# A change to a kernel

A Trainium2 kernel in raw Bass. Each change is traced through the code before it is run; then its result is given, and at the end why.

## The inputs

From the reference program:

~~~python
D_MODEL = 1024
BATCH = 1
SEQ = 256
DEPTH = 1
CHUNK = 64
Q_BLOCK = 128
DA_HEADS = 8
DA_HEAD_DIM = 64
SB_HEADS = 16
SB_HEAD_DIM = 64
DA_QK = DA_HEADS * DA_HEAD_DIM
DA_V = DA_HEADS * 2 * DA_HEAD_DIM
SB_W = SB_HEADS * SB_HEAD_DIM
IN_SIZES = (DA_QK, DA_QK, DA_QK, DA_QK, DA_V, SB_W, SB_W, SB_W, D_MODEL, D_MODEL)
IN_COLS = sum(IN_SIZES)
N_EXPERTS = 32
TOP_K = 4
D_EXPERT = D_MODEL
SWIGLU_LIMIT = 7.0
SWIGLU_ALPHA = 1.702
EXPERT_BLOCK = 256
EPS = 1e-6
kernel_name = "hybrid_diffattn_stickbreak_moe_adaln"
_drawn_inputs = setup_inputs
def setup_inputs(seed: int = 0) -> dict:
    key = jax.random.key(seed)
    ks = jax.random.split(key, 24)
    f32 = jnp.float32
    D, E, F = D_MODEL, N_EXPERTS, D_EXPERT
    nrm = lambda k, shape, s: jax.random.normal(k, shape, f32) * s
    return {
        "x": nrm(ks[0], (BATCH, SEQ, D), 1.0),
        "c": nrm(ks[1], (BATCH, D), 1.0),
        "w_ada": nrm(ks[2], (DEPTH, D, 6 * D), 0.5 * D ** -0.5),
        "b_ada": nrm(ks[3], (DEPTH, 6 * D), 0.02),
        "norm1_g": 1.0 + nrm(ks[4], (DEPTH, D), 0.02),
        "w_in": nrm(ks[5], (DEPTH, D, IN_COLS), D ** -0.5),
        "lam_q1": nrm(ks[6], (DEPTH, DA_HEAD_DIM), 0.1),
        "lam_k1": nrm(ks[7], (DEPTH, DA_HEAD_DIM), 0.1),
        "lam_q2": nrm(ks[8], (DEPTH, DA_HEAD_DIM), 0.1),
        "lam_k2": nrm(ks[9], (DEPTH, DA_HEAD_DIM), 0.1),
        "subln_g": 1.0 + nrm(ks[10], (DEPTH, 2 * DA_HEAD_DIM), 0.02),
        "w_pa": nrm(ks[11], (DEPTH, DA_V, D), DA_V ** -0.5),
        "w_pb": nrm(ks[12], (DEPTH, SB_W, D), SB_W ** -0.5),
        "w_o": nrm(ks[13], (DEPTH, D, D), D ** -0.5),
        "norm2_g": 1.0 + nrm(ks[14], (DEPTH, D), 0.02),
        "router_w": nrm(ks[15], (DEPTH, D, E), D ** -0.5),
        "router_b": nrm(ks[16], (DEPTH, E), 0.01),
        "w_gu": nrm(ks[17], (DEPTH, E, D, 2 * F), D ** -0.5),
        "b_gu": nrm(ks[18], (DEPTH, E, 2 * F), 0.02),
        "w_down": nrm(ks[19], (DEPTH, E, F, D), F ** -0.5),
        "b_down": nrm(ks[20], (DEPTH, E, D), 0.02),
        "final_g": 1.0 + nrm(ks[21], (D,), 0.02),
    }
def setup_inputs(seed=0):
    import zlib
    import numpy as np
    out = dict(_drawn_inputs(seed))
    spreads = {}
    factors = {'norm1_g': 3.512,
     'lam_q1': 4.032,
     'lam_k2': 8.0,
     'subln_g': 10.862,
     'b_gu': 8.0,
     'b_down': 34.804,
     'final_g': 20.578,
     'norm2_g': 3.26,
     'router_b': 4.493}
    for name, (base, spread) in spreads.items():
        noise = np.random.default_rng([zlib.crc32(name.encode()), seed]).standard_normal(out[name].shape)
        drawn = base * np.exp(spread * noise) if base else spread * noise
        out[name] = __import__('jax').numpy.asarray(drawn.astype(out[name].dtype))
    for name, factor in factors.items():
        out[name] = (out[name] * factor).astype(out[name].dtype)
    return out
~~~

## The kernel

This version passes the check below. Parts that the changes do not touch are left out, as marked.

~~~python
import math
from contextlib import ExitStack
import concourse.bass as bass
import numpy as np
from concourse import mybir
F32 = mybir.dt.float32
I32 = mybir.dt.int32
ALU = mybir.AluOpType
ACT = mybir.ActivationFunctionType
AX = mybir.AxisListType
P = 128
D = 1024
T = 256
KT = D // P
TT = T // P
DH = 64
DAH, SBH = 8, 16
CHUNKMASK = 64
NE, TOPK = 32, 4
# ... lines 20 to 25 left out
ADA_COLS = 2048
# ... lines 27 to 33 left out
CAP = 64
FCAP = 32
FURTHER_BLOCKS = (T - CAP) // FCAP
# ... lines 37 to 40 left out
class Order:
    def __init__(self, engine, sem):
        self.engine, self.sem, self.base, self.steps = engine, sem, 0, 0
    def then(self, instruction):
        instruction.then_inc(self.sem, 1)
        self.steps += 1
        self.engine.wait_ge(self.sem, self.base + self.steps)
    def start_at(self, base):
        self.base, self.steps = base, 0
def build(nc, x, c, w_ada, b_ada, norm1_g, w_in, lam_q1, lam_k1, lam_q2, lam_k2, subln_g, w_pa, w_pb, w_o,
          norm2_g, router_w, router_b, w_gu, b_gu, w_down, b_down, final_g, out):
    ctx = ExitStack()
    with ctx:
        def sb(name, shape, dt=F32):
            return ctx.enter_context(nc.sbuf_tensor(name, shape, dt))
        def sem(name):
            return ctx.enter_context(nc.semaphore(name))
        gu_ring = sb("gu_ring", [P, 16, 2048])
        down_ring = sb("down_ring", [P, 4, 2048])
# ... lines 60 to 71 left out
        xres = sb("xres", [P, TT, D])
        xn = sb("xn", [P, TT, D])
        scratch = sb("scratch", [P, 5120])
        at = [0]
        def part(n):
# ... lines 77 to 79 left out
        da_s = part(4 * 384).rearrange("p (b m n) -> p b m n", b=2, m=2)
        sb_t = part(2 * 384).rearrange("p (b n) -> p b n", b=2)
# ... lines 82 to 84 left out
        sb_l = part(3 * 384).rearrange("p (b n) -> p b n", b=3)
        sb_a = part(3 * 384).rearrange("p (b n) -> p b n", b=3)
        dist = part(384)
# ... lines 88 to 92 left out
        xT = part(512).rearrange("p (j a s) -> p j a s", j=4, a=2)
        g_sb = part(512).rearrange("p (j a s) -> p j a s", j=4, a=2)
        sig = part(512).rearrange("p (j a s) -> p j a s", j=4, a=2)
        u_sb = part(512).rearrange("p (j a s) -> p j a s", j=4, a=2)
        act_sb = part(512).rearrange("p (j a s) -> p j a s", j=4, a=2)
        x_raw, g_raw, u_raw, y_sb, g2b = part(512), part(512), part(512), part(512), part(512)
        lg, r_a, r_b = (scratch[:, 3072 + 64 * n:3136 + 64 * n].rearrange("p (t e) -> p t e", t=TT)
# ... lines 100 to 111 stand in the diff
        neg_ones, neg_tri = back[:, 0:P], back[:, P:2 * P]
        vec = sb("vec", [P, R_END])
        bgu = sb("bgu", [P, NE, 16])
        mod = sb("mod", [P, 48])
        a1 = sb("a1", [P, KT])
        a2 = sb("a2", [P, KT])
        lam = sb("lam", [P, 4])
        nsub = sb("nsub", [P, 1])
        stat = sb("stat", [P, 8])
        smax = sb("smax", [P, 2, 4])
        ssum = sb("ssum", [P, 2, 4])
        srec = sb("srec", [P, 2, 4])
        osq = sb("osq", [P, 16])
        rw_sb = sb("rw_sb", [P, KT, NE])
        rb_sb = sb("rb_sb", [1, NE])
        shift = sb("shift", [P, NE])
        top8 = sb("top8", [P, TT, 8])
        r1 = sb("r1", [P, TT, NE + 1])
        sel = sb("sel", [P, TT, NE])
# ... lines 131 to 137 stand in the diff
        vt_pairs = xn[0:12, 1, 0:2 * P]
        fgb = xn[:, 0, :]
        bgu_rows = gu_ring[:, 11, 0:512]
        bank = [ctx.enter_context(nc.psum_tensor(f"bank{n}", [P, 512], F32)) for n in range(8)]
        slot_in = [sem(f"slot_in{n}") for n in range(16)]
# ... lines 143 to 217 left out
        passes_ready = sem("passes_ready")
# ... lines 219 to 223 left out
        xraw_ready = sem("xraw_ready")
        takenT_done = sem("takenT_done")
        xTe_ready = sem("xTe_ready")
# ... lines 227 to 232 left out
        act_ready = sem("act_ready")
        back_done = sem("back_done")
        back_ready = sem("back_ready")
# ... lines 236 to 238 left out
        f_onehot = sem("f_onehot")
        f_gated = sem("f_gated")
        f_taken = sem("f_taken")
        f_xraw = sem("f_xraw")
        f_takenT = sem("f_takenT")
        f_xT_ready = sem("f_xT_ready")
        f_gu_done = sem("f_gu_done")
# ... lines 246 to 251 left out
        f_act = sem("f_act")
# ... lines 253 to 255 left out
        f_added = sem("f_added")
        f_own = sem("f_own")
        f_mark = sem("f_mark")
# ... lines 259 to 266 left out
        def wait_group(eng, group, h):
            chunk = 2 * group + h
            eng.wait_ge(slot_in[group_slots(group)[h]], (chunk // 8 + 1) * 16)
        USES = [7] * 4 + [8] * 4 + [0] * 8
# ... lines 271 to 283 stand in the diff
            return 28 + 2 * n
        def turn_pa(half):
            return 36 + half + (2 if half >= 2 else 0)
# ... lines 287 to 292 left out
        def _(sp):
            def load_gu(expert, half, j):
                first = 8 * half + 2 * j
                sp.dma_start(gu_ring[:, first:first + 2, :].rearrange("p r n -> p (r n)"),
                             w_gu[0, bass.ds(expert, 1), j * 2 * P:(j + 1) * 2 * P, :]
                             .rearrange("a (p r) n -> p (a r n)", r=2)).then_inc(slot_in[first], 16)
            def load_down(expert, a):
                sp.dma_start(down_ring[:, 2 * a:2 * a + 2, :].rearrange("p s n -> p (s n)"),
                             w_down[0, bass.ds(expert, 1), a * 4 * P:(a + 1) * 4 * P, :]
                             .rearrange("a (p r) n -> p (a r n)", r=4)).then_inc(down_in[a], 16)
            def load_group_chunk(n, h):
                w, g = GROUPS[n]
                slot = group_slots(n)[h]
                sp.dma_start(group_chunk(n, h), weights[w][0, h * 512:(h + 1) * 512, g * CW:(g + 1) * CW]
                             .rearrange("(k p) n -> p k n", p=P)).then_inc(slot_in[slot], 16)
            weights = {"in": w_in, "pa": w_pa, "pb": w_pb, "o": w_o}
            for a in range(2):
                for kt in range(KT):
                    if (a, kt) == (0, 2):
                        for rows_, src in ((slice(R_C, R_N1), c[0, :].rearrange("(r f) -> r f", f=P)),
# ... lines 313 to 316 left out
                            sp.dma_start(xn[rows_, 0, 0:P], src).then_inc(small_in, 16)
                    sp.dma_start(ada_chunk(kt, a), w_ada[0, kt * P:(kt + 1) * P, 0:ADA_COLS]
# ... lines 319 to 321 left out
            for n, (w, g) in enumerate(GROUPS):
                if n < 2:
                    continue
                if n == len(GROUPS) - 1:
                    sp.wait_ge(sbpv_done, SBH)
                    for half in range(2):
                        sp.dma_start(y_sb[64 * half:64 * half + NE, :], b_down[0, :, half * 512:(half + 1) * 512]
# ... lines 329 to 332 left out
                if n >= 4:
                    former = GROUPS[n - 4]
                    if former[0] == "ada":
                        sp.wait_ge(ada_read, 2 * (former[1] - 4) + 2)
                    else:
                        sp.wait_ge(filled, 2 * FILL[former] + 2)
                if n == 4:
                    sp.dma_start(bgu_rows, b_gu[0, :, :].rearrange("e (x f) -> (e x) f", f=4 * P)).then_inc(bgu_in, 16)
                    sp.dma_start(rw_sb[:].rearrange("p (j r) e -> p j (r e)", r=2),
                                 router_w[0, :, :].rearrange("(j p r) e -> p j (r e)", p=P, r=2)).then_inc(router_in, 16)
                    sp.dma_start(rb_sb[:], router_b[0:1, :]).then_inc(router_in, 16)
                for h in range(2):
                    slot = group_slots(n)[h]
                    if w == "ada":
                        kt, cols = 2 * (g % 4) + h, slice(g // 4 * ADA_COLS, (g // 4 + 1) * ADA_COLS)
                        sp.dma_start(gu_ring[:, slot, :], w_ada[0, kt * P:(kt + 1) * P, cols]).then_inc(slot_in[slot], 16)
                    else:
                        load_group_chunk(n, h)
            for j in range(4):
                if j == 2:
                    sp.wait_ge(merged_ready, 4)
                    for pair in (2, 3):
                        load_gu(1, 1, pair)
                if j < 3:
                    sp.wait_ge(filled, 2 * (len(FILL) - 3 + j))
                else:
                    sp.wait_ge(mixed_done, 4)
                load_gu(0, 0, j)
            sp.wait_ge(x1_ready, 4)
# ... lines 362 to 374 stand in the diff
                load_item_gu(n * 2 + 1, 1)
                load_item_down(n * 2)
# ... lines 377 to 381 left out
            with sp.Fori(TOGETHER // 2 + 1, PAIRS) as n:
# ... lines 383 to 385 left out
            sp.wait_ge(taken_done, NE + 1)
            sp.dma_start(fgb, final_g.partition_broadcast(P)).then_inc(fg_in, 16)
            for tt in range(TT):
                sp.wait_ge(out_ready, tt + 1)
                sp.dma_start(out[0, tt * P:(tt + 1) * P, :], xres[:, tt, :]).then_inc(out_done, 16)
            sp.wait_ge(out_done, 16 * TT)
        @block.gpsimd
        def _(pool):
            own = Order(pool, pool_own)
            def tri(m, fill, keep_when, base, step, channel):
                return nc.gpsimd.affine_select(out=m, in_=m, compare_op=keep_when, fill=fill, base=base,
                                               pattern=[[step, P]], channel_multiplier=channel)
            nc.gpsimd.memset(ones[:], 1.0).then_inc(consts, 1)
            own.then(nc.gpsimd.memset(ident[:], 0.0))
            tri(ident[:], 1.0, ALU.not_equal, 0, -1, 1).then_inc(consts, 1)
            nc.gpsimd.iota(dist[:, 0:128], pattern=[[-1, 128]], base=0, channel_multiplier=1,
                           allow_small_or_imprecise_dtypes=True).then_inc(consts, 1)
            nc.gpsimd.iota(dist[:, 128:384], pattern=[[-1, 256]], base=P, channel_multiplier=1,
# ... lines 404 to 410 stand in the diff
            tri(neg_tri, 0.0, ALU.is_ge, 0, -1, 1).then_inc(consts, 1)
            own.then(nc.gpsimd.memset(before[:], 1.0))
            tri(before[:], 0.0, ALU.is_gt, 0, 1, -1).then_inc(consts, 1)
            def causal(m):
                v = m.rearrange("p (a n) -> p a n", a=3)[:, 0:3:2, :]
                return nc.gpsimd.affine_select(out=v, in_=v, compare_op=ALU.is_gt, fill=0.0, base=0,
                                               pattern=[[0, 2], [1, P]], channel_multiplier=-1)
# ... lines 418 to 425 left out
        def _(act):
            own = Order(act, act_own)
            A = nc.scalar.activation
            for row, a, b in ((R_LQ, lam_q1, lam_q2), (R_LK, lam_k1, lam_k2)):
                act.dma_start(xn[row:row + 1, 0, 0:DH], a[0:1, :]).then_inc(small_in, 16)
                act.dma_start(xn[row:row + 1, 0, DH:P], b[0:1, :]).then_inc(small_in, 16)
# ... lines 432 to 434 left out
            act.dma_start(xres[:, :, :], x[0, :, :].rearrange("(t p) n -> p t n", p=P)).then_inc(x_in, 16)
            nc.scalar.preload_act_table(ACT.Sqrt)
            act.wait_ge(x_in, 16)
            for tt in range(TT):
                A(hT[:, 4 * tt:4 * tt + 4, :], xres[:, tt, :].rearrange("p (k t) -> p k t", k=4), ACT.Square,
                  accum_out=stat[:, tt:tt + 1]).then_inc(sq_done, 1)
            act.wait_ge(ms_ready, 1)
            A(stat[:, 4:6], stat[:, 2:4], ACT.Sqrt).then_inc(root_ready, 1)
            act.wait_ge(lam_done, 1)
            for n in range(2):
                A(lam[:, n:n + 1], bank[(7, 4)[n]][:, 256:257], ACT.Exp).then_inc(lam_exp, 1)
            def copy_rows(part_):
                act.wait_ge(ada_summed, part_)
                A(rows[part_], bank[5][:, :], ACT.Copy).then_inc(rows_ready, 1)
            act.wait_ge(ada_first, 1)
            A(rows[0][:, 0:T], bank[5][:, 0:T], ACT.Copy).then_inc(rows_ready, 1)
# ... lines 451 to 456 left out
            def empty(g, h, turn):
# ... lines 458 to 468 left out
                A(dst, src, ACT.Copy, scale=scale).then_inc(emptied, 1)
            def differential(s):
# ... lines 471 to 479 left out
                if s >= 3:
# ... lines 481 to 484 left out
                    A(da_wT[:, h % 2, :], bank[6][:, 0:384], ACT.Copy).then_inc(wT_ready, 1)
# ... lines 486 to 495 left out
            A(osq[:], osq[:], ACT.Sqrt).then_inc(root_ready, 1)
            nc.scalar.preload_act_table_set("natural_log_exp_and_others")
            def weigh(h):
# ... lines 499 to 501 left out
                A(sb_a[:, h % 3, :], bank[2 + h % 4][:, 0:384], ACT.Exp).then_inc(sbw_ready, 1)
            def log_part(h):
                act.wait_ge(absz_ready, h + 1)
                own.then(A(sb_t[:, h % 2, :], sb_t[:, h % 2, :], ACT.Exp))
                A(sb_t[:, h % 2, :], sb_t[:, h % 2, :], ACT.Ln, bias=1.0).then_inc(ln_ready, 1)
            for s in range(24):
# ... lines 508 to 515 left out
                if s in (7, 9, 11, 13):
                    n = (s - 7) // 2
                    act.wait_ge(oaT_done, n + 1)
                    A(oaT[:, 2 * n:2 * n + 2, :].rearrange("p k t -> p (k t)"), bank[turn_oaT(n) % 2][:, :], ACT.Copy,
                      scale=nsub[:, 0:1]).then_inc(emptied, 1)
                if s == 19:
                    for n in range(2):
                        act.wait_ge(g1b_done, n + 1)
                        A(g1b[:, n * 512:(n + 1) * 512], bank[turn_g1b(n) % 2][:, :], ACT.Copy).then_inc(emptied, 1)
# ... lines 525 to 530 left out
                if s == SBH + 2:
                    act.wait_ge(emptied, EMPTIED_HT + turn_gate(7) + 1)
                    for i in range(2):
                        A(gateT[:, i, :, :], gateT[:, i, :, :], ACT.Sigmoid).then_inc(sigmoid_ready, 1)
            act.wait_ge(g2b_done, 1)
            A(g2b, bank[TURN_G2B % 2][:, :], ACT.Copy).then_inc(emptied, 1)
            for tt in range(TT):
                act.wait_ge(xT_done, 5 + 2 * tt)
                A(x1T[:, 0:4, tt * P:(tt + 1) * P], bank[(2, 0)[tt]][:, :].rearrange("p (k t) -> p k t", k=4), ACT.Copy
                  ).then_inc(x1T_low, 1)
                act.wait_ge(x1_ready, 2 * tt + 2)
                A(xn[:, tt, :], xres[:, tt, :], ACT.Square, accum_out=stat[:, tt:tt + 1]).then_inc(sq_done, 1)
                act.wait_ge(ms_ready, 3 + tt)
                A(stat[:, 4 + tt:5 + tt], stat[:, 2 + tt:3 + tt], ACT.Sqrt).then_inc(root_ready, 1)
            for tt in range(TT):
                act.wait_ge(top_ready, tt + 1)
                A(r_b[:, tt, :], lg[:, tt, :], ACT.Exp, bias=small[:, tt:tt + 1]).then_inc(gexp_ready, 1)
            def copy_back(item):
                act.wait_ge(back_done, item + 2)
                A(back[:], bank[5][:, 0:T], ACT.Copy).then_inc(back_ready, 1)
# ... lines 551 to 554 left out
            def in_blocks(columns):
                return columns.rearrange("s (j p) -> s j p", p=P)
            def copy_taken(item):
# ... lines 558 to 563 stand in the diff
                A(sig, g_sb, ACT.Sigmoid, scale=ALPHA).then_inc(sig_ready, 1)
                act.wait_ge(gu_used, item * 8 + 8)
# ... lines 566 to 577 stand in the diff
            copy_taken(0)
            copy_back(-1)
# ... lines 580 to 586 stand in the diff
                act.wait_ge(given_added, NE * 4 + 2 * tt + 2)
                A(xn[:, 1, :] if tt else scratch[:, 0:D], xres[:, tt, :], ACT.Square, accum_out=stat[:, tt:tt + 1]
                  ).then_inc(sq_done, 1)
                act.wait_ge(ms_ready, 5 + tt)
                A(stat[:, 4 + tt:5 + tt], stat[:, 2 + tt:3 + tt], ACT.Sqrt).then_inc(root_ready, 1)
        @block.vector
        def _(dve):
            own = Order(dve, dve_own)
            V = nc.vector
            def root_mean(n, tiles_done):
                dve.wait_ge(sq_done, 2 * tiles_done)
                V.tensor_scalar(stat[:, 2:4], stat[:, 0:2], 1.0 / D, EPS, ALU.mult, ALU.add).then_inc(ms_ready, 1)
# ... lines 599 to 610 left out
            V.tensor_copy(c_cols, vec[:, R_C:R_C + KT].unsqueeze(2).to_broadcast([P, KT, 32])).then_inc(vec_ready, 1)
# ... lines 612 to 614 left out
            for tt in range(TT):
                V.tensor_scalar(xn[:, tt, :], xres[:, tt, :], stat[:, 6 + tt:7 + tt], None, ALU.mult
# ... lines 617 to 619 left out
            own.then(V.tensor_scalar(lam[:, 2:3], lam[:, 2:3], -LAM_INIT, None, ALU.add))
# ... lines 621 to 624 left out
            def first_norm(a):
# ... lines 626 to 628 left out
                own.then(V.tensor_tensor(of(mod[:, 0:16]), of(bank[7][:, 0:16]), of(vec[:, R_ADA:R_ADA + 16]), ALU.add))
                V.scalar_tensor_tensor(a1[:, 4 * a:4 * a + 4], mod[:, M_SC1 + 4 * a:M_SC1 + 4 * a + 4], 1.0,
                                       vec[:, R_N1 + 4 * a:R_N1 + 4 * a + 4], op0=ALU.add, op1=ALU.mult).then_inc(mod_ready, 1)
# ... lines 632 to 662 left out
            def combine(h):
# ... lines 664 to 670 left out
                dve.wait_ge(dve_own, own.base + own.steps)
# ... lines 672 to 712 left out
            V.tensor_scalar(osq[:], osq[:], 1.0 / (2 * DH), EPS, ALU.mult, ALU.add).then_inc(ms_ready, 1)
# ... lines 714 to 728 left out
            V.tensor_tensor(oav, oav, osq[:].unsqueeze(2).to_broadcast([P, 16, P]), ALU.mult).then_inc(oa_ready, 1)
            for pair in range(SBH // 2 + 2):
# ... lines 731 to 737 left out
                if pair == 0:
                    dve.wait_ge(cols_done, ADA_PARTS + 1)
                    own.then(V.tensor_tensor(mod[:, 16:48], bank[7][:, 16:48], vec[:, R_ADA + 16:R_ADA + 48], ALU.add))
                    V.scalar_tensor_tensor(a2[:], mod[:, M_SC2:M_SC2 + 8], 1.0, vec[:, R_N2:R_N2 + 8],
                                           op0=ALU.add, op1=ALU.mult).then_inc(mod_ready, 1)
# ... lines 743 to 747 left out
                if pair >= 2:
                    dve.wait_ge(sbpv_done, 2 * pair - 2)
                    V.tensor_copy(obT[:, pair - 2, :], bank[6 + pair % 2][:, 0:T]).then_inc(obT_ready, 1)
# ... lines 751 to 766 left out
            for n in range(4):
# ... lines 768 to 772 left out
                V.tensor_tensor(dst, dst, tmp[:, n % 2, :], ALU.add).then_inc(merged_ready, 1)
# ... lines 774 to 776 left out
            V.tensor_tensor(shift[:], shift[:], bank[1][:, KT * NE:(KT + 1) * NE], ALU.add).then_inc(shift_ready, 1)
            dve.wait_ge(shift_ready, 1)
            def route(tt):
# ... lines 780 to 783 left out
                V.tensor_scalar(small[:, tt:tt + 1], top8[:, tt, 0:1], -1.0, None, ALU.mult).then_inc(top_ready, 1)
                fourth = top8[:, tt, TOPK - 1:TOPK]
                own.then(V.tensor_scalar(sel[:, tt, :], lg[:, tt, :], fourth, None, ALU.is_gt))
                own.then(V.tensor_reduce(small[:, 2 + tt:3 + tt], sel[:, tt, :], AX.X, ALU.add))
                own.then(V.tensor_scalar(r_a[:, tt, :], lg[:, tt, :], fourth, None, ALU.is_equal))
                own.then(V.tensor_tensor_scan(r1[:, tt, 0:NE], r_a[:, tt, :], ones[:, 0:NE],
                                              small[:, 2 + tt:3 + tt], op0=ALU.add, op1=ALU.mult))
                own.then(V.scalar_tensor_tensor(r_a[:, tt, :], r1[:, tt, 0:NE], TOPK + 0.5, r_a[:, tt, :],
                                                op0=ALU.is_lt, op1=ALU.mult))
                V.tensor_tensor(sel[:, tt, :], sel[:, tt, :], r_a[:, tt, :], ALU.add).then_inc(sel_ready, 1)
                dve.wait_ge(sel_ready, tt + 1)
            def add_mixed(n):
                tt, cols = n // 2, slice((n % 2) * 512, (n % 2 + 1) * 512)
# ... lines 797 to 799 left out
                own.then(V.tensor_tensor(tmp[:, n % 2, :], bank[(0, 1, 6, 7)[n]][:, :], g1b[:, cols], ALU.mult))
                V.tensor_tensor(xres[:, tt, cols], xres[:, tt, cols], tmp[:, n % 2, :], ALU.add).then_inc(x1_ready, 1)
            def rank(tt):
                dve.wait_ge(rank_done, tt + 1)
                own.then(V.scalar_tensor_tensor(r1[:, tt, 0:NE], bank[2 + tt][:, 0:NE], 1.0, sel[:, tt, :],
                                                op0=ALU.add, op1=ALU.mult))
            def pick_first(tt):
                return V.tensor_scalar(onehot[:, tt, :], iota[:], r1[:, tt, 0:1], None, ALU.is_equal)
            add_mixed(0)
            add_mixed(1)
            for tt in range(TT):
# ... lines 811 to 814 left out
                V.tensor_scalar(stat[:, 2 + tt:3 + tt], stat[:, tt:tt + 1], 1.0 / D, EPS, ALU.mult, ALU.add
# ... lines 816 to 818 left out
                V.tensor_scalar(xn[:, tt, :], xres[:, tt, :], stat[:, 6 + tt:7 + tt], None, ALU.mult
# ... lines 820 to 823 left out
                if tt == 0:
                    add_mixed(3)
                    V.memset(r1[:, :, NE:NE + 1], 0.0)
                    rank(0)
                    pick_first(0).then_inc(first_picked, 1)
# ... lines 829 to 835 stand in the diff
            own.then(V.tensor_tensor(r_b[:], r_b[:], sel[:], ALU.mult))
            own.then(V.tensor_reduce(small[:, 4:6], r_b[:], AX.X, ALU.add))
            own.then(V.reciprocal(small[:, 6:8], small[:, 4:6]))
            V.memset(gated[:], 0.0)
            own.then(V.tensor_tensor(gates[:, :, 0:NE], r_b[:], small[:, 6:8].unsqueeze(2).to_broadcast([P, TT, NE]), ALU.mult))
            own.then(V.tensor_copy(gated[:, :, 0, 0:NE], gates[:, :, 0:NE]))
            V.tensor_copy(gated[:, :, 1, 0:NE], gates[:, :, 0:NE]).then_inc(gated_ready, 1)
            def pick(item):
                for tt in range(TT):
                    last = V.tensor_scalar(onehot[:, tt, :], iota[:], r1[:, tt, bass.ds(item, 1)], None, ALU.is_equal)
# ... lines 846 to 848 left out
            def take(item):
                dve.wait_ge(takenT_done, item + 1)
                own.then(V.tensor_tensor(xT, blocks(6), wide(a2[:, :]), ALU.mult))
                V.tensor_tensor(xT, xT, wide(mod[:, M_SH2:M_SH2 + 8]), ALU.add).then_inc(xTe_ready, 1)
            def blocks(b):
                return bank[b][:, :].rearrange("p (j a s) -> p j a s", j=4, a=2)
            def wide(t):
# ... lines 856 to 862 stand in the diff
            V.tensor_tensor(y_sb, y_sb, g2b, ALU.mult).then_inc(y_ready, 1)
            def add_given(item):
                for n in range(4):
                    tt, half = n // 2, n % 2
                    cols = slice(half * 512, (half + 1) * 512)
# ... lines 868 to 873 stand in the diff
                for tt in range(TT):
                    for a in range(2):
                        last = V.tensor_scalar(gated[:, tt, a, :], iota[:], r1[:, tt, bass.ds(item, 1)],
                                               gates[:, tt, bass.ds(item, 1)], ALU.is_equal, ALU.mult)
                        if 2 * tt + a < 3:
                            own.then(last)
# ... lines 880 to 885 stand in the diff
                dve.wait_ge(gmin_ready, item + 1)
                dve.wait_ge(sig_ready, item + 1)
                own.then(V.tensor_tensor(sig, sig, g_sb, ALU.mult))
                dve.wait_ge(uT_done, item + 1)
                for a in range(2):
                    u, u_bias = u_sb[:, :, a, :], bias[:, 8 + 4 * a:12 + 4 * a].unsqueeze(2).to_broadcast([P, 4, CAP])
                    own.then(V.tensor_tensor(u, blocks(3)[:, :, a, :], u_bias, ALU.add))
# ... lines 893 to 898 stand in the diff
            further_own = Order(dve, f_own)
            FURTHER = 1 + 1 + 1 + 1 + 1
            def further(expert, b, k):
                f = further_own
                dve.wait_ge(f_mark, k + 1)
                f.start_at(k * FURTHER)
                bias = bgu[:, bass.ds(expert, 1), :].rearrange("p e r -> p (e r)")
                def by_rows(t):
                    return t.rearrange("p (a j) -> p j a", a=2).unsqueeze(3).to_broadcast([P, 4, 2, FCAP])
                def by_quarters(t):
                    return t.rearrange("p (q c) -> p c q", c=2).unsqueeze(3).to_broadcast([P, 2, 4, FCAP])
# ... lines 910 to 927 stand in the diff
                f.then(V.tensor_tensor(u, raw[:, :, 2:4, :], by_rows(bias[:, 8:16]), ALU.add))
                f.then(V.tensor_scalar(u, u, LIMIT, -LIMIT, ALU.min, ALU.max))
# ... lines 930 to 936 stand in the diff
                for n in range(4):
# ... lines 938 to 953 stand in the diff
            dve.wait_ge(fg_in, 16)
            for tt in range(TT):
                dve.wait_ge(sq_done, 5 + tt)
                V.tensor_scalar(stat[:, 2 + tt:3 + tt], stat[:, tt:tt + 1], 1.0 / D, EPS, ALU.mult, ALU.add
# ... lines 958 to 961 left out
                V.scalar_tensor_tensor(xres[:, tt, :], xres[:, tt, :], stat[:, 6 + tt:7 + tt], fgb,
                                       op0=ALU.mult, op1=ALU.mult).then_inc(out_ready, 1)
        @block.tensor
        def _(pe):
# ... lines 966 to 968 left out
            nc.tensor.transpose(bank[7][:, 0:R_END], vt, ident[0:R_END, 0:R_END]).then_inc(vecT_done, 1)
            pe.wait_ge(pairs_in, 32)
            for r in range(2):
                last = nc.tensor.transpose(bank[5][:, 12 * r:12 * r + 12], vt_pairs[:, r:2 * P:2], ident[0:12, 0:12])
# ... lines 973 to 978 left out
            def ada_products(kt, chunk):
                for q in range(4):
                    last = M(bank[5][32 * q:32 * q + 32, 0:T], c_cols[:, kt, :], chunk[:, q // 2, q % 2 * T:(q % 2 + 1) * T],
# ... lines 982 to 990 left out
            def ada_columns(part_):
                pe.wait_ge(rows_ready, part_ + 1)
                for q in (0, 2):
                    in_pairs = 4 * part_ + q in (M_SH2 // 4, M_SC2 // 4)
                    for blk in range(4):
                        cols = slice(16 * part_ + 4 * q + blk, 16 * part_ + 4 * q + blk + 5, 4)
                        first = 2 * P * (blk // 2) + blk % 2
# ... lines 998 to 1025 left out
            def project(g, h, b, turn):
# ... lines 1027 to 1039 left out
                cols = slice((2 * h + b) * P, (2 * h + b + 1) * P)
# ... lines 1041 to 1045 left out
            def differential(s):
                if s < DAH:
# ... lines 1048 to 1050 left out
                    for n in range(2):
                        for i in range(2):
                            part = slice(64 * i, 64 * i + 64)
# ... lines 1054 to 1056 left out
                            else:
                                M(bank[2 + i][:, 128:384], q[:, P:T], k, start=True, stop=True).then_inc(scores_done, 1)
# ... lines 1059 to 1066 left out
                if s >= 4:
# ... lines 1068 to 1072 left out
                    cols = slice(h * P, (h + 1) * P)
                    M(dst[:, 0:128], wt[:, 0:P], v_sb[:, 0, 0, cols], start=True, stop=True)
                    M(dst[:, 128:256], wt[:, P:2 * P], v_sb[:, 0, 0, cols], start=True, stop=False)
                    M(dst[:, 128:256], wt[:, 2 * P:3 * P], v_sb[:, 0, 1, cols], start=False, stop=True).then_inc(pv_done, 1)
# ... lines 1077 to 1115 left out
            def heads_z(pair):
# ... lines 1117 to 1123 left out
                for n in range(2):
                    for i in range(2):
                        h, part = 2 * pair + i, slice(64 * i, 64 * i + 64)
# ... lines 1127 to 1140 left out
            def heads_values(pair):
# ... lines 1142 to 1148 left out
                for n in range(2):
                    for i in range(2):
                        h = 2 * pair + i
                        dst = bank[6 + pair % 2][64 * i:64 * i + 64, :]
                        a, cols = sb_a[:, h % 3, :], slice(h * DH, (h + 1) * DH)
# ... lines 1154 to 1229 left out
            def transpose_x1(tt, half, b):
                pe.wait_ge(x1_ready, 2 * tt + half + 1)
                for n in range(4):
                    first = half * 512 + (n // 2) * 2 * P + n % 2
# ... lines 1234 to 1274 left out
            def take(item, tiles=range(TT), early=False):
# ... lines 1276 to 1279 left out
                for tt in tiles:
                    for a in range(2):
                        last = M(bank[4][64 * a:64 * a + 64, :], onehot[:, tt, :], xn[:, tt, a * 512:(a + 1) * 512],
# ... lines 1283 to 1285 left out
            def transposes(b, src):
                for j in range(4):
                    last = nc.tensor.transpose(bank[b][:, j * P:(j + 1) * P], src[:, j * P:(j + 1) * P], ident[:])
                return last
            def take_transposed(item):
                pe.wait_ge(xraw_ready, item + 1)
                transposes(6, x_raw).then_inc(takenT_done, 1)
            def way_back(item):
                pe.wait_ge(gated_ready, item + 2)
                for tt in range(TT):
                    last = nc.tensor.transpose(bank[5][:, tt * P:(tt + 1) * P],
                                               gated[:, tt, :, :].rearrange("p a s -> p (a s)"), ident[:])
                last.then_inc(back_done, 1)
            def give(item):
                pe.wait_ge(y_ready, item + 2)
                pe.wait_ge(back_ready, item + 2)
                for n in range(4):
                    tt, a = n // 2, n % 2
                    rows_ = slice(64 * a, 64 * a + 64)
# ... lines 1305 to 1310 stand in the diff
                        a = f % 2
                        last = M(bank[f // 2][64 * a:64 * a + 64, :], xT[:, kt % 4, kt // 4, :],
                                 gu_ring[:, 8 * half + kt, f * 512:(f + 1) * 512],
# ... lines 1314 to 1318 left out
                for kt in range(KT):
                    if kt % 2 == 0:
                        pe.wait_ge(slot_in[8 * half + kt], fills * 16 + 16 * USES[8 * half + kt])
# ... lines 1322 to 1333 left out
                take(item + 1, (0,))
                pe.wait_ge(raw_ready, item * 2 + 2)
# ... lines 1336 to 1341 stand in the diff
                    if kt % (KT // 2) == 0:
                        pe.wait_ge(act_ready, item * 2 + (1 + 2 * kt // KT))
                    if kt % 4 == 0:
                        pe.wait_ge(down_in[kt // 4], item * 16 + 16)
                    for a in range(2):
                        last = M(bank[7][64 * a:64 * a + 64, :], act_sb[:, kt % 4, kt // 4, :],
                                 down_ring[:, kt // 2, (kt % 2) * D + a * 512:(kt % 2) * D + (a + 1) * 512],
                                 start=kt == 0, stop=kt == KT - 1, skip_group_check=True)
# ... lines 1350 to 1377 stand in the diff
                                 start=kt == 0, stop=kt == KT - 1, skip_group_check=True)
                last.then_inc(f_gu_done, 1)
                pe.wait_ge(f_raw, k + 1)
                transposes(2, g_raw).then_inc(f_guT_done, 1)
                pe.wait_ge(y_ready, expert + 1)
                pe.wait_ge(f_act, k + 1)
                for kt in range(KT):
                    if kt % 4 == 0:
# ... lines 1386 to 1392 stand in the diff
                pe.wait_ge(f_back_ready, k + 1)
                pe.wait_ge(f_y_ready, k + 1)
# ... lines 1395 to 1404 stand in the diff
            for tt in range(TT):
                last = M(bank[0][0:NE, 0:1], sel[:, tt, :], ones[:, 0:1], start=tt == 0, stop=tt == TT - 1)
# ... lines 1407 to 1410 left out
            M(bank[3][0:1, 0:NE], over[:, FURTHER_BLOCKS:FURTHER_BLOCKS + 1], ident[0:NE, 0:NE], start=True, stop=True)
            M(bank[3][0:1, NE:2 * NE], over[:, FURTHER_BLOCKS:FURTHER_BLOCKS + 1], before[0:NE, 0:NE], start=True, stop=True).then_inc(passes_done, 1)
            way_back(-1)
            take_transposed(0)
# ... lines 1415 to 1421 stand in the diff
        "w_o", "norm2_g", "router_w", "router_b", "w_gu", "b_gu", "w_down", "b_down", "final_g"]
def kernel(**inputs):
# ... lines 1424 to 1431 left out
    args.append(nc.dram_tensor("out", (1, T, D), F32, kind="ExternalOutput").ap())
    build(nc, *args)
    return run_bass_kernel_spmd(nc, [arrays], core_ids=[0]).results[0]["out"]
~~~

## The check

Each version is built for the chip and then run in the instruction-level simulator with its race detector on. The run must end, and the outputs must be finite and agree with the reference within bounds. A version can fail by a data race, a semaphore race, a deadlock, NaN or inf, wrong values, a read of memory that it has not written, or a refusal by the build. The simulator fills memory that was never written with NaN and refuses most reads of bytes that still belong to an earlier tile.

## Change 1, to the kernel above

~~~diff
--- before.py
+++ after.py
@@ -100,12 +100,15 @@
                         for n in range(3))
         f_xT = u_sb.rearrange("p j a s -> p (j a s)")[:, 0:KT * FCAP].rearrange("p (c q s) -> p c q s", c=2, q=4)
         f_y = g_raw
-        f_back = u_raw[:, 0:T]
+        f_back, f_x = u_raw[:, 0:T], u_raw[:, T:T + 2 * P]
+        f_act_sb = g_sb[:, :, :, FCAP:2 * FCAP]
         ident = sb("ident", [P, P])
         ones = sb("ones", [P, P])
         before = sb("before", [P, P])
         iota = sb("iota", [P, CAP])
-        pass_start = sb("pass_start", [P, FURTHER_BLOCKS])
+        pass_start = sb("pass_start", [P, FURTHER_BLOCKS + 1])
+        f_pick = sb("f_pick", [P, TT, FCAP])
+        f_gates = sb("f_gates", [P, TT, 2, 2 * FCAP])
         onehot = sb("onehot", [P, TT, CAP])
         gated = sb("gated", [P, TT, 2, CAP])
         back = sb("back", [P, T])
@@ -131,7 +134,7 @@
         gates = sb("gates", [P, TT, NE])
         over = sb("over", [NE, FURTHER_BLOCKS + 1])
         passes_f = sb("passes_f", [1, 2, NE])
-        passes = sb("passes", [1, 2, NE], I32)
+        passes = sb("passes", [1, 3, NE], I32)
         small = sb("small", [P, 8])
         first_of = ident[:, 0:P:32]
         vt = xn[0:R_END, 0, 0:P]
@@ -271,13 +274,17 @@
         def ada_chunk(kt, a):
             chunk = down_ring[:, kt, :] if kt < 4 else gu_ring[:, 7 + kt, :]
             return chunk.rearrange("p (q n) -> p q n", q=2)[:, :, a * CW:(a + 1) * CW]
-        def further_passes(eng, expert, one_pass):
-            count = eng.value_load(passes[0:1, 0, bass.ds(expert, 1)], min_val=0, max_val=FURTHER_BLOCKS)
+        def further_count(eng, expert):
+            return eng.value_load(passes[0:1, 0, bass.ds(expert, 1)], min_val=0, max_val=FURTHER_BLOCKS)
+        def further_passes(eng, expert, count, one_pass):
             with eng.If(count > 0):
                 before_it = eng.value_load(passes[0:1, 1, bass.ds(expert, 1)], min_val=0, max_val=T * TOPK // FCAP)
-                with eng.Fori(0, FURTHER_BLOCKS) as b:
-                    with eng.If(count > b):
-                        one_pass(b, before_it + b)
+                with eng.Fori(0, 2) as part:
+                    with eng.If(count > part * (FURTHER_BLOCKS // 2)):
+                        with eng.Fori(0, FURTHER_BLOCKS // 2) as n:
+                            b = part * (FURTHER_BLOCKS // 2) + n
+                            with eng.If(count > b):
+                                one_pass(b, before_it + b)
         def turn_gate(half):
             return 24 + half + max(0, half - 3)
         def turn_oaT(n):
@@ -362,13 +369,17 @@
             sp.wait_ge(g2b_done, 1)
             load_gu(1, 1, 1)
             def load_item_gu(item, half):
+                passes_made = sp.value_load(passes[0:1, 2, bass.ds(item - 1, 1)], min_val=1, max_val=T * TOPK // FCAP + 1)
                 for j in range(4):
                     sp.wait_ge(gu_used, item * 8 + (2 * j - 14))
+                    if j == 0:
+                        sp.wait_ge(f_gu_done, passes_made)
                     load_gu(item, half, j)
             def load_item_down(item):
                 for a in range(2):
                     sp.wait_ge(down_used, item * 2 + (a - 1))
                     load_down(item, a)
+            sp.wait_ge(passes_ready, 1)
             load_item_gu(2, 0)
             load_item_down(1)
             with sp.Fori(1, TOGETHER // 2) as n:
@@ -404,7 +415,7 @@
                            allow_small_or_imprecise_dtypes=True).then_inc(consts, 1)
             nc.gpsimd.iota(iota[:], pattern=[[1, CAP]], base=1, channel_multiplier=0,
                            allow_small_or_imprecise_dtypes=True).then_inc(consts, 1)
-            nc.gpsimd.iota(pass_start[:], pattern=[[FCAP, FURTHER_BLOCKS]], base=CAP, channel_multiplier=0,
+            nc.gpsimd.iota(pass_start[:], pattern=[[FCAP, FURTHER_BLOCKS + 1]], base=CAP, channel_multiplier=0,
                            allow_small_or_imprecise_dtypes=True).then_inc(consts, 1)
             nc.gpsimd.memset(neg_ones, -1.0).then_inc(consts, 1)
             own.then(nc.gpsimd.memset(neg_tri, -1.0))
@@ -558,6 +569,7 @@
                 act.wait_ge(taken_done, item + 1)
                 A(x_raw.rearrange("s (b r p) -> s b r p", b=2, r=2), by_pairs(bank[4][:, :]), ACT.Copy).then_inc(xraw_ready, 1)
             def expert(item):
+                count = further_count(act, item)
                 act.wait_ge(g_done, item + 1)
                 A(in_blocks(g_raw), by_fours(bank[0][:, :]), ACT.Copy).then_inc(raw_ready, 1)
                 act.wait_ge(gmin_ready, item + 1)
@@ -566,12 +578,13 @@
                 A(in_blocks(u_raw), by_fours(bank[1][:, :]), ACT.Copy).then_inc(raw_ready, 1)
                 copy_taken(item + 1)
                 copy_back(item)
+                further_passes(act, item, count, further)
             def further(b, k):
                 act.wait_ge(f_taken, k + 1)
-                A(in_blocks(x_raw[:, 0:2 * P]), bank[4][:, 0:2 * P].rearrange("s (p r) -> s r p", r=2), ACT.Copy).then_inc(f_xraw, 1)
+                A(in_blocks(f_x), bank[4][:, 0:2 * P].rearrange("s (p r) -> s r p", r=2), ACT.Copy).then_inc(f_xraw, 1)
                 act.wait_ge(f_back_done, k + 1)
                 A(f_back, bank[5][:, 0:T], ACT.Copy).then_inc(f_back_ready, 1)
-                act.wait_ge(f_gu_done, k + 1)
+                act.wait_ge(f_gu_done, k + 2)
                 A(in_blocks(g_raw), by_fours(bank[0][:, :]), ACT.Copy).then_inc(f_raw, 1)
                 act.wait_ge(f_gmin, k + 1)
                 A(sig[:, :, :, 0:FCAP], g_sb[:, :, :, 0:FCAP], ACT.Sigmoid, scale=ALPHA).then_inc(f_sig, 1)
@@ -580,7 +593,6 @@
             act.wait_ge(passes_ready, 1)
             nc.scalar.preload_act_table(ACT.Sigmoid)
             with act.Fori(0, NE) as n:
-                further_passes(act, n, further)
                 expert(n)
             A(small[:, 0:1], stat[:, 4:5], ACT.Sqrt)
             for tt in range(TT):
@@ -829,7 +841,7 @@
             rank(1)
             pick_first(1).then_inc(onehot_ready, 1)
             dve.wait_ge(counts_done, 1)
-            own.then(V.tensor_scalar(over[:, 0:FURTHER_BLOCKS], pass_start[0:NE, :], bank[0][0:NE, 0:1], None, ALU.is_lt))
+            own.then(V.tensor_scalar(over[:, 0:FURTHER_BLOCKS], pass_start[0:NE, 0:FURTHER_BLOCKS], bank[0][0:NE, 0:1], None, ALU.is_lt))
             V.tensor_reduce(over[:, FURTHER_BLOCKS:FURTHER_BLOCKS + 1], over[:, 0:FURTHER_BLOCKS], AX.X, ALU.add
                             ).then_inc(over_ready, 1)
             dve.wait_ge(gexp_ready, 2)
@@ -856,7 +868,8 @@
                 return t.rearrange("p (a j) -> p j a", a=2).unsqueeze(3).to_broadcast([P, 4, 2, CAP])
             dve.wait_ge(passes_done, 1)
             own.then(V.tensor_copy(passes_f[:].rearrange("p a e -> p (a e)"), bank[3][0:1, 0:2 * NE]))
-            V.tensor_copy(passes[:], passes_f[:]).then_inc(passes_ready, 1)
+            V.tensor_scalar(passes[:, 2, :], passes_f[:, 1, :], 1.0, None, ALU.add)
+            V.tensor_copy(passes[:, 0:2, :], passes_f[:]).then_inc(passes_ready, 1)
             take(0)
             dve.wait_ge(bdown_in, 32)
             dve.wait_ge(emptied, EMPTIED_HT + TURN_G2B + 1)
@@ -868,6 +881,15 @@
                     dve.wait_ge(given_done, item * 4 + (n + 5))
                     V.tensor_tensor(xres[:, tt, cols], xres[:, tt, cols], bank[4 + n][:, :], ALU.add
                                     ).then_inc(given_added, 1)
+            def further_pick(expert, first, made):
+                for tt in range(TT):
+                    V.tensor_scalar(f_pick[:, tt, :], iota[:, 0:FCAP], first,
+                                    r1[:, tt, bass.ds(expert, 1)], ALU.add, ALU.is_equal).then_inc(f_onehot, 1)
+                dve.wait_ge(f_onehot, made * 2 + 2)
+                for tt in range(TT):
+                    V.tensor_scalar(f_gates[:, tt, :, :].rearrange("p a (k s) -> p (a k) s", k=2),
+                                    f_pick[:, tt, :].unsqueeze(1).to_broadcast([P, 4, FCAP]),
+                                    gates[:, tt, bass.ds(expert, 1)], None, ALU.mult).then_inc(f_gated, 1)
             def expert(item):
                 bias = bgu[:, bass.ds(item, 1), :].rearrange("p e r -> p (e r)")
                 dve.wait_ge(back_ready, item + 1)
@@ -880,6 +902,8 @@
                 last.then_inc(gated_ready, 1)
                 pick(item + 1)
                 add_given(item - 1)
+                further_pick(item, pass_start[:, 0:1], item)
+                count = further_count(dve, item)
                 dve.wait_ge(gT_done, item + 1)
                 own.then(V.tensor_tensor(g_sb, blocks(2), wide(bias[:, 0:8]), ALU.add))
                 V.tensor_scalar(g_sb, g_sb, LIMIT, None, ALU.min).then_inc(gmin_ready, 1)
@@ -893,6 +917,7 @@
                     own.then(V.tensor_scalar(u, u, LIMIT, -LIMIT, ALU.min, ALU.max))
                     V.scalar_tensor_tensor(act_sb[:, :, a, :], u, 1.0, sig[:, :, a, :], op0=ALU.add, op1=ALU.mult
                                            ).then_inc(act_ready, 1)
+                further_passes(dve, item, count, lambda b, k: further(item, b, k))
                 take(item + 1)
                 dve.wait_ge(down_used, item * 2 + 2)
                 V.tensor_tensor(y_sb, bank[7][:, :], g2b, ALU.mult).then_inc(y_ready, 1)
@@ -910,18 +935,11 @@
                 taken = bank[6][:, 0:KT * FCAP].rearrange("p (c q s) -> p c q s", c=2, q=4)
                 raw = bank[2][:, :].rearrange("p (j f s) -> p j f s", j=4, f=4)
                 g, u, sg = g_sb[:, :, :, 0:FCAP], u_sb[:, :, :, 0:FCAP], sig[:, :, :, 0:FCAP]
-                for tt in range(TT):
-                    V.tensor_scalar(onehot[:, tt, 0:FCAP], iota[:, 0:FCAP], pass_start[:, bass.ds(b, 1)],
-                                    r1[:, tt, bass.ds(expert, 1)], ALU.add, ALU.is_equal).then_inc(f_onehot, 1)
-                dve.wait_ge(f_onehot, k * 2 + 2)
-                dve.wait_ge(back_ready, expert + 1)
-                for tt in range(TT):
-                    V.tensor_scalar(gated[:, tt, :, :].rearrange("p a (k s) -> p (a k) s", k=2),
-                                    onehot[:, tt, 0:FCAP].unsqueeze(1).to_broadcast([P, 4, FCAP]),
-                                    gates[:, tt, bass.ds(expert, 1)], None, ALU.mult).then_inc(f_gated, 1)
+                dve.wait_ge(act_ready, expert * 2 + 2)
                 dve.wait_ge(f_takenT, k + 1)
                 f.then(V.tensor_tensor(f_xT, taken, by_quarters(a2[:, :]), ALU.mult))
                 V.tensor_tensor(f_xT, f_xT, by_quarters(mod[:, M_SH2:M_SH2 + 8]), ALU.add).then_inc(f_xT_ready, 1)
+                further_pick(expert, pass_start[:, bass.ds(b + 1, 1)], expert + k + 1)
                 dve.wait_ge(f_guT_done, k + 1)
                 f.then(V.tensor_tensor(g, raw[:, :, 0:2, :], by_rows(bias[:, 0:8]), ALU.add))
                 V.tensor_scalar(g, g, LIMIT, None, ALU.min).then_inc(f_gmin, 1)
@@ -930,7 +948,7 @@
                 dve.wait_ge(f_gmin, k + 1)
                 dve.wait_ge(f_sig, k + 1)
                 f.then(V.tensor_tensor(sg, sg, g, ALU.mult))
-                V.scalar_tensor_tensor(act_sb[:, :, :, 0:FCAP], u, 1.0, sg, op0=ALU.add, op1=ALU.mult).then_inc(f_act, 1)
+                V.scalar_tensor_tensor(f_act_sb, u, 1.0, sg, op0=ALU.add, op1=ALU.mult).then_inc(f_act, 1)
                 assert f.steps == FURTHER
                 dve.wait_ge(f_down_done, k + 1)
                 V.tensor_tensor(f_y, bank[7][:, :], g2b, ALU.mult).then_inc(f_y_ready, 1)
@@ -938,16 +956,16 @@
                     tt, half = n // 2, n % 2
                     cols = slice(half * 512, (half + 1) * 512)
                     dve.wait_ge(f_given, k * 4 + (n + 1))
-                    V.tensor_tensor(xres[:, tt, cols], xres[:, tt, cols], bank[4 + n][:, :], ALU.add).then_inc(f_added, 1)
+                    V.tensor_tensor(xres[:, tt, cols], xres[:, tt, cols], bank[n][:, :], ALU.add).then_inc(f_added, 1)
                 dve.wait_ge(f_added, k * 4 + 4)
                 V.memset(small[:, 7:8], 0.0).then_inc(f_mark, 1)
             PER = 3 + 1 + 1 + 1 + 2 * 2 + 1
             start = own.steps
             dve.wait_ge(passes_ready, 1)
             V.memset(small[:, 7:8], 0.0).then_inc(f_mark, 1)
+            V.memset(small[:, 6:7], 0.0).then_inc(f_gu_done, 1)
             with dve.Fori(0, NE) as n:
                 own.start_at(n * PER + start)
-                further_passes(dve, n, lambda b, k: further(n, b, k))
                 expert(n)
                 assert own.steps == PER
             add_given(NE - 1)
@@ -1305,6 +1323,7 @@
                     M(bank[4 + n][:, :], back[rows_, tt * P:(tt + 1) * P], y_sb[rows_, :], start=True, stop=True
                       ).then_inc(given_done, 1)
             def expert(item, half, fills):
+                count = further_count(pe, item)
                 pe.wait_ge(xTe_ready, item + 1)
                 def gate_up(kt, parts):
                     for f in parts:
@@ -1336,6 +1355,7 @@
                 transposes(3, u_raw).then_inc(uT_done, 1)
                 take(item + 1, (1,))
                 way_back(item)
+                further_passes(pe, item, count, lambda b, k: further(item, half, fills, k))
                 for kt in range(KT):
                     if kt == KT // 2:
                         take_transposed(item + 1)
@@ -1350,28 +1370,27 @@
                     if kt % 4 == 3:
                         last.then_inc(down_used, 1)
             def further(expert, half, fills, k):
-                pe.wait_ge(xTe_ready, expert + 1)
-                pe.wait_ge(back_ready, expert + 1)
-                pe.wait_ge(f_onehot, k * 2 + 2)
+                pe.wait_ge(xraw_ready, expert + 2)
+                pe.wait_ge(f_onehot, (expert + k) * 2 + 2)
                 for tt in range(TT):
                     for q in range(4):
-                        last = M(bank[4][FCAP * q:FCAP * (q + 1), 0:2 * P], onehot[:, tt, 0:FCAP],
+                        last = M(bank[4][FCAP * q:FCAP * (q + 1), 0:2 * P], f_pick[:, tt, :],
                                  xn[:, tt, q * 2 * P:(q + 1) * 2 * P], start=tt == 0, stop=tt == TT - 1,
                                  skip_group_check=True)
                 last.then_inc(f_taken, 1)
-                pe.wait_ge(f_gated, k * 2 + 2)
+                pe.wait_ge(f_gated, (expert + k) * 2 + 2)
+                pe.wait_ge(back_ready, expert + 2)
                 for tt in range(TT):
                     last = nc.tensor.transpose(bank[5][:, tt * P:(tt + 1) * P],
-                                               gated[:, tt, :, :].rearrange("p a s -> p (a s)"), ident[:])
+                                               f_gates[:, tt, :, :].rearrange("p a s -> p (a s)"), ident[:])
                 last.then_inc(f_back_done, 1)
                 pe.wait_ge(f_xraw, k + 1)
                 for c in range(2):
-                    last = nc.tensor.transpose(bank[6][:, c * P:(c + 1) * P], x_raw[:, c * P:(c + 1) * P], ident[:])
+                    last = nc.tensor.transpose(bank[6][:, c * P:(c + 1) * P], f_x[:, c * P:(c + 1) * P], ident[:])
                 last.then_inc(f_takenT, 1)
+                pe.wait_ge(f_mark, k + 1)
                 pe.wait_ge(f_xT_ready, k + 1)
                 for kt in range(KT):
-                    if kt % 2 == 0:
-                        pe.wait_ge(slot_in[8 * half + kt], fills * 16 + 16 * USES[8 * half + kt])
                     for f in range(4):
                         last = M(bank[0][FCAP * f:FCAP * (f + 1), :], f_xT[:, kt % 2, kt // 2, :],
                                  gu_ring[:, 8 * half + kt, f * 512:(f + 1) * 512],
@@ -1386,7 +1405,7 @@
                         pe.wait_ge(down_in[kt // 4], expert * 16 + 16)
                     for a in range(2):
                         row = 64 * a + FCAP * (kt % 2)
-                        last = M(bank[7][row:row + FCAP, :], act_sb[:, kt % 4, kt // 4, 0:FCAP],
+                        last = M(bank[7][row:row + FCAP, :], f_act_sb[:, kt % 4, kt // 4, :],
                                  down_ring[:, kt // 2, (kt % 2) * D + a * 512:(kt % 2) * D + (a + 1) * 512],
                                  start=kt < 2, stop=kt >= KT - 2, skip_group_check=True)
                 last.then_inc(f_down_done, 1)
@@ -1395,10 +1414,8 @@
                 for n in range(4):
                     tt, a = n // 2, n % 2
                     rows_ = slice(64 * a, 64 * a + 64)
-                    M(bank[4 + n][:, :], f_back[rows_, tt * P:(tt + 1) * P], f_y[rows_, :], start=True, stop=True
+                    M(bank[n][:, :], f_back[rows_, tt * P:(tt + 1) * P], f_y[rows_, :], start=True, stop=True
                       ).then_inc(f_given, 1)
-                pe.wait_ge(f_added, k * 4 + 4)
-                nc.tensor.transpose(bank[2][:, 0:P], ident[:], ident[:])
             take(0, (0,), early=True)
             keep_busy(3, 6)
             rank(1)
@@ -1415,7 +1432,6 @@
             pe.wait_ge(passes_ready, 1)
             with pe.Fori(0, PAIRS) as n:
                 for half in range(2):
-                    further_passes(pe, n * 2 + half, lambda b, k: further(n * 2 + half, half, n + 1, k))
                     expert(n * 2 + half, half, n + 1)
             give(NE - 1)
 _INS = ["x", "c", "w_ada", "b_ada", "norm1_g", "w_in", "lam_q1", "lam_k1", "lam_q2", "lam_k2", "subln_g", "w_pa", "w_pb",
~~~

### Trace

1. Hunks in order.
   - Layout: `f_x` is `u_raw[:, 256:512]`, `f_act_sb` is the upper half of `g_sb`, `pass_start` has 7 columns, and `f_pick` and `f_gates` are new.
   - `passes` gets a third row. `further_count` is split off, and the passes loop becomes 2 by 3.
   - SP: `load_item_gu` reads `passes[2, item-1]` and waits on `f_gu_done`.
   - Pool: `pass_start` iota is wider.
   - ACT: passes follow `copy_back(item)`, copy to `f_x`, and wait `f_gu_done` at k+2.
   - DVE: row 2 of `passes` is written, `further_pick` is added, passes follow `act_sb`, the result adds read `bank[n]`, and a memset increments `f_gu_done`.
   - PE: passes come after `way_back(item)`, with new waits and banks 0 to 3 for the given products; the closing `f_added` wait and the transpose are gone.

2. Shapes. FURTHER_BLOCKS = (256 - 64)/32 = 6. `b = part*3 + n` runs 0..5, so `bass.ds(b + 1, 1)` reaches column 6 of 7. `over` reads `pass_start[0:NE, 0:6]`, matching its first six columns. `f_pick` and `f_gates` add 256 + 1024 bytes per partition. The full space total cannot be formed from the printed lines, and the growth is small.

3. `passes` row 2. `before` keeps 1 where column > row, so row 1 counts passes of earlier experts only. Row 2 is that plus 1, at most 33, which is the stated max. Its write carries no increment, but the `tensor_copy` behind it does. The Trainium skill describes VectorE's queue as strict FIFO, so row 2 is written before `passes_ready`; SP waits on that before its first load.

4. Does SP overwrite weights still needed by a pass? Item 2 goes into half 0, used by expert 0. It reads `passes[2, 1]` = passes of expert 0, plus 1. The extra 1 is the DVE memset's increment, so all gate-up products of expert 0's passes must be done. For item 31, index 30 counts passes through expert 29, the former owner of that half. The wait sits at j = 0, and the later loads follow it on SP. The down weights of expert e are held until `down_used`, which comes after its passes.

5. Can PE's increment of `f_gu_done` stand in for the DVE's? PE's first one needs `f_xT_ready`, from a DVE instruction behind the memset in its FIFO. ACT's k+2 therefore needs PE's k+1 increments. `small[:, 6:7]` was last read by the `gates` product, which `own.then` waited for.

6. Banks inside a pass.
   - Bank 4: `xraw_ready` at expert+2 means `copy_taken(expert+1)` has read it.
   - Bank 5: `back_ready` at expert+2 means `copy_back(expert)` has read it.
   - Banks 6 and 7 held the former item's given products. The adds precede `further_pick` on DVE, and PE waits for that pick's exact `f_onehot` count.
   - Banks 0 to 3 at the give: `f_y_ready` follows the DVE reads of 2 and 3. `f_raw` and `raw_ready` cover ACT's reads of 0 and 1.
   - The next pass writes bank 0 only after `f_mark` k+1, behind the previous adds. With `f_added` gone, the next expert is held by `xTe_ready`, made by `take(item + 1)` behind the passes on DVE.

7. Scratch overlap. `x_raw` now holds the next item's rows and is left alone. `f_x` and `f_back` in `u_raw` are written after `f_taken` and `f_back_done`, which PE issues after `transposes(3, u_raw)`. `act_sb` survives to the main down product. `f_act_sb` and g use disjoint halves, and DVE waits `act_ready` at expert*2+2 before touching `u_sb`. PE reads of `f_pick` and `f_gates` finish before `f_takenT`, which DVE awaits before making the next pick.

8. Waiting cycle? During expert e, PE needs the DVE pick, then ACT's `f_x`, then DVE's `f_xT`, and so on. DVE has reached its pass before `take(e+1)`, and ACT after `copy_back(e)`. Main down and `take_transposed` come later on PE. No circle appears in the printed lines.

9. The counts of `f_onehot`. Each `further_pick` adds 2. One call per expert is unconditional, `further_pick(item, pass_start[:, 0:1], item)`. One more comes per pass, `further_pick(expert, ..., expert + k + 1)`, where k = `before_it + b` is the global pass number.
   - Pass call: earlier picks are expert+1 first picks plus k pass picks, so waiting (expert+k+1)*2+2 is exact.
   - PE: pass k of an expert uses pick number expert+k, so (expert+k)*2+2 is exact.
   - First call: earlier picks are item plus all earlier passes, but `made` is only `item`.

10. Run that call. Expert 0, no passes yet: the semaphore starts at 0, the wait is for 2, exact. Suppose one pass has run before expert 5. The semaphore stands at (5+1)*2 = 12 on entry. `dve.wait_ge(f_onehot, made * 2 + 2)` asks for 12, already met before either new `f_pick` write completes. With two earlier passes it stands at 14, also met. At expert 31 with m earlier passes it stands at 62+2m against 64. The wait is void for every m of 1 or more.

11. What did that wait guard? `V.tensor_scalar(f_pick[:, tt, :], ...)` for tt = 0, 1 is followed by `f_gates` products reading `f_pick[:, tt, :]`. Nothing else stands between. This is a VectorE read-after-write, and the Trainium skill's VectorE page says the engine's drain does not make such a read safe without a semaphore. One intervening op hid the staleness in its measurement, but that is not an ordering. The kernel guards such pairs with `own.then` or `f.then`. The read of `f_pick` is therefore unordered in every expert after the first pass, whether or not that expert has passes.

12. Does any pass run? It needs an expert with more than 64 of the 256 tokens, the mean being 256*4/32 = 32. The routing input includes the attention result with `subln_g` scaled by 10.862 and a shared `M_SH2` shift, so tokens are correlated and uneven loads are plausible. The printed lines do not give the counts.

13. Weighing. Weight reloads, banks, scratch reuse and waiting order hold. The one fault is the first pick's wait, short by twice the number of earlier passes, leaving `f_pick` to `f_gates` unordered on VectorE. In-order simulated values could still come out right, so the race detector would be what reports it, provided some expert before the last overflows. The forecast is a data race.

Verdict before the run: it fails with a data race (chance of passing: 17 in 100).

### Result

The version failed with a data race.

~~~text
RaceCondition: Single-core race (core 0)
READ(f_pick) without proper synchronization with prior op WRITE(f_pick) which is DVE instruction #1004, but this READ is only synchronized with DVE instructions through #998.
Prior Instruction I-1747 : DVE TensorScalarPtr out=[dt.float32@f_pick_set:[[64, 128], [1, 32]]] in=[dt.float32@iota_set:[[64, 128], [1, 32]], dt.float32@pass_start_set:[[7, 128], [1, 1]], dt.float32@r1_set:R[DVE_tmp_1682][[66, 128], [1, 1]]] op0=AluOpType.add reverse0=False op1=AluOpType.is_equal reverse1=False apply_transpose=False is_tensor_scalar_addr=False is_scalar_tensor_tensor=False is_tensor_tensor_scan=False negate_second_output=False  update:S[f_onehot]++1
Current Instruction I-1754 : DVE TensorScalarPtr wait:S[f_onehot]>=R[DVE_tmp_1751] out=[dt.float32@f_gates_set:[[256, 128], [1, 128]]] in=[dt.float32@f_pick_set:[[64, 128], [0, 4], [1, 32]], dt.float32@gates_set:R[DVE_tmp_1684][[64, 128], [1, 1]]] op0=AluOpType.mult reverse0=False op1=AluOpType.bypass reverse1=False apply_transpose=False is_tensor_scalar_addr=False is_scalar_tensor_tensor=False is_tensor_tensor_scan=False negate_second_output=False  update:S[f_gated]++1
~~~

## Trying a fix

Steps 9 to 11 found this. I-1747 writes `f_pick` with a fixed `pass_start` column, so it is the expert's first call; I-1754 reads it behind the short `f_onehot` wait, ordered only through #998, before #1004. That call must also count earlier experts' passes.

~~~diff
--- before.py
+++ after.py
@@ -903,5 +903,6 @@
                 pick(item + 1)
                 add_given(item - 1)
-                further_pick(item, pass_start[:, 0:1], item)
+                passes_before = dve.value_load(passes[0:1, 1, bass.ds(item, 1)], min_val=0, max_val=T * TOPK // FCAP)
+                further_pick(item, pass_start[:, 0:1], item + passes_before)
                 count = further_count(dve, item)
                 dve.wait_ge(gT_done, item + 1)
~~~

On entry `f_onehot` stands at 2 * (item + `passes_before`), so the new wait counts exactly both new `f_pick` writes and also equals the count PE asks for in that expert's first pass. Row 1 of `passes` is ready before the loop. The risks are one more register on VectorE and a fault in the reordered passes that the race hid; the recounted banks, scratch and weight waits show none. Chance of passing: 80 in 100.

The patched version passed the check.

The pass confirms that the repaired target lets the run end without a race and with values in bounds; the patched version was not run on a chip. It cures the fault: the target includes both writes' increments. No part of the change is given up; each expert adds one register load, and VectorE now really waits for its picks. The same sum could instead be loaded once, before `further_passes`, and handed to it.

## Why change 1 failed

The deciding rule is the code's own count, enforced by the checker: a wait guards two writes that raise its semaphore only if its target includes their increments. Before the change every printed increment of `f_onehot` belonged to a pass, so the pass number alone gave an exact target, `k * 2 + 2`.

On a chip the outcome is unclear. The VectorE page calls a same-engine read-after-write unsafe without a semaphore, yet found that one intervening op removed the staleness. Here one op lies between each write and its read. Not run.

The trace in hindsight. Steps 9 to 11 decided it, and they hold: every pick counted, then the short target, then the read left bare.

Step 12 was a guess, as the token counts are not printed. The result very likely settles it: at least one earlier pass ran, because with none the wait is exact. Step 2 left the space total open, and this build reached the simulator. Step 8 covers printed lines only; the patched version, with the same order of passes, ended.

To carry over. When a change adds increments to a semaphore, as here with a fixed call per item beside a data-dependent one, recount every wait target on it, including those of items that follow the first data-dependent call.
